# Transformer block: windowed attention with sinks, gated FFN, final RMS norm

A Trainium2 kernel in Tile, and a series of changes to it. Each change is traced through the code, then its result is given.

Each fp32 matmul operand is split into a high and a low float32r part, and TensorE accumulates the partial products of these parts in PSUM. Python generators wrapped in `Stream` advance the projection matmuls a few steps at a time between the stages of 32 attention units, and `att_iter` runs scores, softmax, transposes and values of neighbouring units in a software pipeline. Later matmuls advance a `Queue` whose ticks release norms, sums and weight splits. SBUF rows rotate through the tags `xa`, `xb` and `wbc`, weights through `raw` and `wc`, and PSUM tiles through the tags `g` and `a` with four slots each. Semaphores are generated from the recorded tile accesses, so code order and slot counts decide what waits for what.

## The inputs

The reference program's inputs, by name, type and shape:

~~~text
x: float32 [1, 1024, 1024]
norm_mix: float32 [1, 1024]
norm_ffn: float32 [1, 1024]
swa_w_in: float32 [1, 1024, 1536]
swa_sinks: float32 [1, 16]
swa_w_out: float32 [1, 1024, 1024]
moba_w_in: float32 [0, 1024, 1536]
moba_w_out: float32 [0, 1024, 1024]
gla_w_in: float32 [0, 1024, 3088]
gla_w_decay_up: float32 [0, 16, 512]
gla_b_decay: float32 [0, 512]
gla_out_norm: float32 [0, 256]
gla_w_out: float32 [0, 1024, 1024]
hgrn_w_in: float32 [0, 1024, 4096]
hgrn_lb_logits: float32 [1, 1024]
hgrn_out_norm: float32 [0, 128]
hgrn_w_out: float32 [0, 1024, 1024]
ffn_w_gate_up: float32 [1, 1024, 5632]
ffn_w_down: float32 [1, 2816, 1024]
final_norm: float32 [1024]
~~~

## The kernel

This version passes the check below. Parts that the changes do not touch are left out, as marked.

~~~python
from contextlib import ExitStack
import numpy as np
import concourse.bass as bass
import concourse.tile as tile
from concourse import mybir
from concourse._compat import with_exitstack
from concourse.masks import make_identity
F32 = mybir.dt.float32
F32R = mybir.dt.float32r
AF = mybir.ActivationFunctionType
ALU = mybir.AluOpType
PSUM = bass.MemoryType.PSUM
DRAM = bass.MemoryType.DRAM
P = 128
T = 1024
D = 1024
NT = T // P
NK = D // P
HD = 64
NH = 16
NKV = 4
G = NH // NKV
FF = 2816
NF = FF // P
EPS = 1e-6
NEG = -3.0e38
# ... lines 27 to 40 left out
):
# ... lines 42 to 48 left out
    def f(ap):
        return ap.bitcast(F32)
    def split(hi, lo, src, hi_eng, lo_eng):
        if hi_eng is nc.scalar:
            nc.scalar.activation(hi, src, AF.Copy)
        else:
            hi_eng.tensor_copy(hi, src)
        lo_eng.tensor_tensor(lo, src, f(hi), ALU.subtract)
    const = ctx.enter_context(tc.tile_pool(name="const", bufs=1))
    hpool = ctx.enter_context(tc.tile_pool(name="hpool", bufs=1))
    rows = ctx.enter_context(tc.tile_pool(name="rows", bufs=1, side="right", reuse_waits="tile"))
    wp = ctx.enter_context(tc.tile_pool(name="wp", bufs=3, side="right"))
    dram = ctx.enter_context(tc.tile_pool(name="scratch", bufs=1, space=DRAM))
    psg = ctx.enter_context(tc.tile_pool(name="psum_g", bufs=4, space=PSUM))
    psa = ctx.enter_context(tc.tile_pool(name="psum_a", bufs=4, space=PSUM))
    ident = const.tile([P, P], F32, name="ident")
    small = const.tile([P, 2 + 3 * NH + 8], F32, name="small")
    sink_bc, sink_sc, nslope = (small[:, 2 + i * NH : 2 + (i + 1) * NH] for i in range(3))
    qscale = small[:, 2 + 3 * NH :]
    HH = hpool.tile([P, 4, 2, NK, 2 * P], F32R, name="HH")
    q_dram = [[dram.tile([P, 4, G, P], F32, name=f"qs_{i}_{kv}") for kv in range(NKV)] for i in range(2)]
    x2_dram = [dram.tile([P, D], F32, name=f"x2s_{t}") for t in range(NT)]
    act_dram = [dram.tile([P, T], F32, name=f"act_{c}") for c in range(NF)]
    def hslot(t):
        return HH[:, t // 2], (t % 2) * P
    def o_slot(n, p):
        off = (n % 2) * P
        return HH[:, n // 2, :, p * G : (p + 1) * G, off : off + P]
    def row(name, tag):
        return rows.tile([P, D], F32, tag=tag, name=name, bufs={"xa": 4, "xb": 2, "wbc": 1}[tag])
    def stats(name):
        return rows.tile([P, 4], F32, tag="ssq", name=name, bufs=4)
    class Norm:
        def __init__(self, t, xt, w_row, key):
            self.t, self.xt, self.w_row, self.key = t, xt, w_row, key
        def scale(self, halves=False):
            key = f"{self.key}_{self.t}"
            self.xn = row(f"xn_{key}", "xb")
            ssq = stats(f"ssq_{key}")
            if halves:
                h = D // 2
                nc.scalar.activation(self.xn[:, :h], self.xt[:, :h], AF.Square, accum_out=ssq[:, 0:1])
                nc.vector.scalar_tensor_tensor(
                    self.xn[:, h:], self.xt[:, h:], 1.0, self.xt[:, h:], ALU.mult, ALU.mult, accum_out=ssq[:, 3:4]
                )
                nc.gpsimd.tensor_tensor(ssq[:, 0:1], ssq[:, 0:1], ssq[:, 3:4], ALU.add)
            else:
                nc.scalar.activation(self.xn, self.xt, AF.Square, accum_out=ssq[:, 0:1])
            nc.gpsimd.tensor_scalar(ssq[:, 1:2], ssq[:, 0:1], 1.0 / D, EPS, ALU.mult, ALU.add)
            nc.gpsimd.tensor_tensor(ssq[:, 2:3], ssq[:, 1:2], small[:, 0:1], ALU.pow)
            self.r = ssq[:, 2:3]
        def apply(self, parts=1):
            w = D // parts
            for i in range(parts):
                s = slice(i * w, i * w + w)
                nc.vector.scalar_tensor_tensor(
                    self.xn[:, s], self.xt[:, s], self.r, self.w_row[:, s], ALU.mult, ALU.mult
                )
        def transpose(self):
            self.pts = []
            for b in range(2):
                pt = psa.tile([P, 4, P], F32, tag="a", name=f"pt_{self.key}_{self.t}_{b}")
                for i in range(4):
                    k = 4 * b + i
                    nc.tensor.transpose(pt[:, i, :], self.xn[:, k * P : (k + 1) * P], ident)
                self.pts.append(pt)
        def store(self):
            slot, off = hslot(self.t)
            for b in range(2):
                hi = slot[:, 0, 4 * b : 4 * b + 4, off : off + P]
                lo = slot[:, 1, 4 * b : 4 * b + 4, off : off + P]
                split(hi, lo, self.pts[b], nc.scalar, nc.vector)
    class Weights:
        def __init__(self):
            self.jobs, self.nl, self.ns, self.lo = [], 0, 0, {}
            self.target, self.held = 0, False
        def add(self, key, shape, loader, lo_eng, alloc=None):
            alloc = alloc or (lambda shape, name: wp.tile(shape, F32R, tag="wc", name=name, bufs=3))
            self.jobs.append((key, shape, loader, lo_eng, alloc))
        def load(self, upto):
            while self.nl < min(upto, len(self.jobs)):
                key, shape, loader, _, _ = self.jobs[self.nl]
                raw = wp.tile([P] + shape, F32, tag="raw", name=f"raw_{key}", bufs=3)
                loader(raw)
                self.lo[self.nl] = raw
                self.nl += 1
        def split(self, upto):
            while self.ns < min(upto, len(self.jobs)):
                self.load(self.ns + 1)
                key, shape, _, lo_eng, alloc = self.jobs[self.ns]
                w = alloc([P, 2] + shape, f"wc_{key}")
                split(w[:, 0], w[:, 1], self.lo[self.ns], nc.scalar, lo_eng)
                self.lo[self.ns] = w
                self.ns += 1
                self.load(self.ns + 3)
        def want(self, upto):
            self.target = max(self.target, upto)
            if not self.held:
                self.split(self.target)
        def get(self, i):
            self.split(i + 1)
            return self.lo[i]
    W = Weights()
    def cols(src, c0, cn=P):
        def go(raw):
            nc.sync.dma_start(raw, src[:, c0 : c0 + cn].rearrange("(k p) n -> p k n", p=P))
        return go
    def wo_rows(c, nh, raw):
        p, g = c // G, c % G
        for par in range(2):
            r0 = ((2 * p + par) * G + g) * HD
            nc.sync.dma_start(
                raw[par * HD : (par + 1) * HD],
                w_out[r0 : r0 + 2 * HD, nh * 512 : nh * 512 + 512].rearrange("(c d) n -> d c n", d=HD),
            )
    for half in range(2):
        for i in range(10):
            c0 = D + i * P if i < 2 else (i - 2) * P
            W.add(f"c{half}_{i}", [NK, P], cols(w_in, c0), nc.gpsimd)
    def add_wo(key, c, nh, eng, alloc=None):
        jobs[key, c // 2] = len(W.jobs)
        W.add(f"{key}_{nh}_{c}", [2, 512], lambda raw: wo_rows(c, nh, raw), eng, alloc)
    jobs = {}
    for nh in range(2):
        for c in range(0, 8, 2):
            add_wo(f"o0{nh}", c, nh, nc.gpsimd)
    for key, engs in (("oA", (nc.gpsimd, nc.gpsimd)), ("oB", (nc.vector, nc.gpsimd))):
        for c in range(0, 8, 2):
            for nh in range(2):
                add_wo(f"{key}{nh}", c, nh, engs[nh])
    class Stream:
        def __init__(self, gen):
            self.gen, self.late, self.done = gen, [], False
        def tick(self):
            ready = [e for e in self.late if e[0] <= 0]
            self.late = [[e[0] - 1, e[1]] for e in self.late if e[0] > 0]
            for e in ready:
                e[1]()
        def run(self, n):
            for _ in range(n):
                try:
                    delayed = next(self.gen)
                except StopIteration:
                    self.done = True
                    break
                if delayed:
                    self.late.append([6, delayed])
                self.tick()
        def finish(self):
            while not self.done:
                self.run(1)
            for e in self.late:
                e[1]()
            self.late = []
# ... lines 203 to 214 left out
    vpool_cm = tc.tile_pool(name="vpool", bufs=1)
    vpool = vpool_cm.__enter__()
    VV = vpool.tile([P, NT, 2, 4, HD], F32R, name="VV")
    kpool_cm = tc.tile_pool(name="kpool", bufs=1, side="right")
    kpool = kpool_cm.__enter__()
    KH = kpool.tile([P, NKV, T], F32R, name="KH")
    KL = kpool.tile([P, NKV, T], F32R, name="KL")
    early_cm = tc.tile_pool(name="early", bufs=1)
    early = early_cm.__enter__()
    new_qst = [lambda name: early.tile([P, 2, 4, P], F32R, tag="qst", name=name, bufs=2)]
    def slope(h):
        return float(np.exp2(np.float32(-8.0 * (h + 1) / NH)))
    def qkv_steps(half):
        for i in range(10):
            ts_ = slice(half * 512, half * 512 + 512)
            j = half * 10 + i
            wc = W.get(j)
            ps = psg.tile([P, 512], F32, tag="g", name=f"pc_{half}_{i}")
            def evac(i=i, ps=ps, ts_=ts_):
                if i < 2:
                    for par in range(2):
                        r = slice(par * HD, par * HD + HD)
                        r2 = slice((1 - par) * HD, (1 - par) * HD + HD)
                        kv = 2 * i + par
                        nc.scalar.activation(KH[r, kv, ts_], ps[r], AF.Copy)
                        nc.vector.tensor_tensor(KL[r, kv, ts_], ps[r], f(KH[r, kv, ts_]), ALU.subtract)
                        nc.sync.dma_start(f(KH[r2, kv, ts_]), f(KH[r, kv, ts_]))
                        nc.sync.dma_start(f(KL[r2, kv, ts_]), f(KL[r, kv, ts_]))
                    return
                kv, gp = (i - 2) // 2, (i - 2) % 2
                qst = new_qst[0](f"qst_{half}_{i}")
                pv = ps.rearrange("p (n q) -> p n q", n=4)
                qsc = qscale[:, i - 2 : i - 1]
                nc.scalar.activation(qst[:, 0], pv, AF.Copy, scale=qsc)
                nc.vector.scalar_tensor_tensor(qst[:, 1], pv, qsc, f(qst[:, 0]), ALU.mult, ALU.subtract)
                for gi in range(2):
                    src = f(qst[gi * HD : (gi + 1) * HD])
                    for hl in range(2):
                        row = hl if kv % 2 == 0 else 1 - hl
                        dst = q_dram[half][kv][row * HD : (row + 1) * HD, :, gp * 2 + gi]
                        nc.sync.dma_start(dst, src[:, hl])
            yield from gemm_steps(ps, wc, half, lambda j=j: W.want(j + 3), evac)
# ... lines 257 to 259 left out
    def load_x(t):
        xts[t] = row(f"x_{t}", "xa")
        nc.sync.dma_start(xts[t], x[t * P : (t + 1) * P, :])
    wbc = row("wbc_mix", "wbc")
    wv = early.tile([P, 2, NK, 256], F32R, name="wv")
    wv_raw = [wp.tile([P, 4, 256], F32, tag="raw", name=f"wv_raw_{i}", bufs=3) for i in range(2)]
    def load_wv(k2):
        nc.sync.dma_start(
            wv_raw[k2],
            w_in[k2 * 512 : k2 * 512 + 512, 1280:1536].rearrange("(k p) n -> p k n", p=P),
        )
# ... lines 271 to 281 left out
    warm = psa.tile([P, 4, P], F32, tag="a", name="warm")
# ... lines 283 to 285 left out
    def wv_hi(k2):
        s = slice(4 * k2, 4 * k2 + 4)
        nc.scalar.activation(wv[:, 0, s], wv_raw[k2], AF.Copy)
    def wv_lo(k2, eng):
        s = slice(4 * k2, 4 * k2 + 4)
        eng.tensor_tensor(wv[:, 1, s], wv_raw[k2], f(wv[:, 0, s]), ALU.subtract)
    vps = {}
    def v_mm(t, part, order):
        slot, off = hslot(t)
        if part == 0:
            vps[t] = psg.tile([P, 4, HD], F32, tag="g", name=f"pv_{t}")
        seq = [(0, hl, 4 * kh + k) for kh in range(2) for hl in range(2) for k in range(4)]
        seq += [(1, 0, k) for k in range(NK)]
        for n, (wl, hl, k) in list(enumerate(seq))[order]:
            nc.tensor.matmul(
                vps[t], slot[:, hl, k, off : off + P], wv[:, wl, k], start=(n == 0), stop=(n == 3 * NK - 1)
            )
    def v_evac(t):
        vt = VV[:, t].rearrange("p a (b c) d -> p a b c d", b=2)
        pv = vps[t].rearrange("p (a b) d -> p a b d", a=2)
        for par in range(2):
            nc.scalar.activation(vt[:, :, par, par, :], pv[:, :, par, :], AF.Copy)
        for par in range(2):
            nc.vector.tensor_tensor(
                vt[:, :, par, 1 - par, :], pv[:, :, par, :], f(vt[:, :, par, par, :]), ALU.subtract
            )
    def n_scale(t, **k):
        norms[t] = Norm(t, xts[t], wbc, "a")
        norms[t].scale(**k)
    n_scale(0, halves=True)
    nc.vector.tensor_copy(wv[:, 0, :4], wv_raw[0])
    norms[0].apply(parts=2)
    load_x(4)
    norms[0].transpose()
    wv_lo(0, nc.gpsimd)
    n_scale(1)
    norms[0].store()
# ... lines 323 to 327 left out
    for t in range(1, 4):
        cut = 16 if t == 1 else 12
        v_mm(t - 1, 0, slice(0, cut))
        norms[t].transpose()
        norms[t].store()
        n_scale(t + 2)
        norms[t + 1].apply()
        if t + 5 < NT:
            load_x(t + 5)
        v_mm(t - 1, 1, slice(cut, 24))
        v_evac(t - 1)
        if t > 1:
            W.split(t - 1)
    v_mm(3, 0, slice(0, 24))
    v_evac(3)
    for b in range(8):
        for gi in range(2):
            nc.gpsimd.memset(qscale[gi * HD : (gi + 1) * HD, b : b + 1], HD**-0.5 / slope(2 * b + gi))
    for h in range(NH):
        nc.gpsimd.memset(nslope[:, h : h + 1], -slope(h))
    s0 = Stream(qkv_steps(0))
    for t in range(4, NT):
        s0.run(12)
        norms[t].transpose()
        norms[t].store()
        if t + 2 < NT:
# ... lines 354 to 356 left out
        s0.run(12)
        v_mm(t, 0, slice(0, 24))
        s0.run(4)
        v_evac(t)
    early_cm.__exit__(None, None, None)
    att_cm = tc.tile_pool(name="att", bufs=2)
    att = att_cm.__enter__()
    new_qst[0] = lambda name: row(name, "xa").bitcast(F32R).rearrange("p (a n q) -> p a n q", a=2, n=4)
    dist = att.tile([P, 2 * P], F32, name="dist", bufs=1)
    junk = att.tile([P, 512], mybir.dt.bfloat16, name="junk", bufs=1)
    def make_tables():
        nc.gpsimd.iota(
            dist, [[-1, 2 * P]], base=P, channel_multiplier=1, allow_small_or_imprecise_dtypes=True
        )
        nc.gpsimd.affine_select(dist, dist, [[-1, 2 * P]], ALU.is_ge, -NEG, base=P, channel_multiplier=1)
        nc.gpsimd.affine_select(dist, dist, [[1, 2 * P]], ALU.is_gt, -NEG, base=0, channel_multiplier=-1)
        for h in range(NH):
            nc.gpsimd.tensor_scalar(
                sink_sc[:, h : h + 1], sink_bc[:, h : h + 1], 1.0 / slope(h), 0.0, ALU.mult, ALU.add
            )
    class Unit:
        def __init__(self, u):
            self.n, self.kv = u // NKV, u % NKV
            self.key = f"{self.n}_{self.kv}"
            self.p, self.par = self.kv // 2, self.kv % 2
            self.rows = slice(self.par * HD, self.par * HD + HD)
            self.orow = slice((1 - self.par) * HD, (1 - self.par) * HD + HD)
            self.b0 = 0 if self.n else P
        def load(self):
            self.qt = att.tile([P, G, P], F32R, tag="qt", name=f"qt_{self.key}", bufs=2)
            nc.sync.dma_start(f(self.qt), q_dram[self.n // 4][self.kv][:, self.n % 4])
        def scores(self):
            n, kv, b0, key = self.n, self.kv, self.b0, self.key
            w0 = max(n - 1, 0) * P
            win = slice(w0, w0 + 2 * P)
            nw = 2 * P - b0
            self.tt = att.tile([P, G, 2 * P], F32, tag="t", name=f"t_{key}", bufs=3)
            self.st = att.tile([P, 6, G], F32, tag="st", name=f"st_{key}", bufs=4)
            st = self.st
            for gp in range(2):
                ps = psa.tile([P, 2, 2 * P], F32, tag="a", name=f"s_{key}_{gp}")
                for i in range(2):
                    g = gp * 2 + i
                    nc.tensor.matmul(ps[:, i], self.qt[:, g], KH[:, kv, win], start=True, stop=False)
                    nc.tensor.matmul(ps[:, i], self.qt[:, g], KL[:, kv, win], start=False, stop=True)
                gs = slice(gp * 2, gp * 2 + 2)
                for i in range(2):
                    g = gp * 2 + i
                    h = kv * G + g
                    nc.vector.tensor_tensor_reduce(
                        self.tt[:, g, b0:], ps[:, i, :nw], dist[:, b0:], scale=1.0,
                        scalar=sink_sc[:, h : h + 1], op0=ALU.subtract, op1=ALU.max, accum_out=st[:, 0, g : g + 1],
                    )
                hs = slice(kv * G + gp * 2, kv * G + gp * 2 + 2)
                nc.vector.tensor_tensor(st[:, 1, gs], st[:, 0, gs], nslope[:, hs], ALU.mult)
        def exps(self):
            st, b0 = self.st, self.b0
            for g in range(G):
                nc.scalar.activation(
                    self.tt[:, g, b0:], self.tt[:, g, b0:], AF.Exp, bias=st[:, 1, g : g + 1],
                    scale=slope(self.kv * G + g),
                    accum_out=st[:, 3, g : g + 1],
                )
            sk = sink_bc[:, self.kv * G : (self.kv + 1) * G]
            nc.gpsimd.tensor_tensor(st[:, 2], sk, st[:, 1], ALU.add)
            nc.scalar.activation(st[:, 4], st[:, 2], AF.Exp)
        def normalise(self):
            st, b0 = self.st, self.b0
            nc.vector.tensor_tensor(st[:, 5], st[:, 3], st[:, 4], ALU.add)
            nc.vector.reciprocal(st[:, 2], st[:, 5])
            for g in range(G):
                nc.gpsimd.tensor_scalar(
                    self.tt[:, g, b0:], self.tt[:, g, b0:], st[:, 2, g : g + 1], 0.0, ALU.mult, ALU.add
                )
        def transpose(self):
            self.pts, self.prs = [], []
            for b in (0, 1) if self.n else (1,):
                pt = psa.tile([P, G, P], F32, tag="a", name=f"pt_{self.key}_{b}")
                for g in range(G):
                    nc.tensor.transpose(pt[:, g], self.tt[:, g, b * P : (b + 1) * P], ident)
                self.pts.append((pt, b))
        def split_p(self):
            for pt, b in self.pts:
                pr = att.tile([P, 2, G, P], F32R, tag="pr", name=f"pr_{self.key}_{b}", bufs=3)
                split(pr[:, 0], pr[:, 1], pt, nc.scalar, nc.vector)
                self.prs.append((pr, self.n - 1 + b))
        def values(self):
            self.po = psa.tile([P, G, P], F32, tag="a", name=f"po_{self.key}")
            cnt = 0
            for pr, blk in self.prs:
                for hl in range(2):
                    nc.tensor.matmul(
                        self.po,
                        VV[:, blk, self.p].rearrange("p (a b) d -> p a b d", a=2)[:, self.par],
                        pr[:, hl],
                        start=(cnt == 0),
                        stop=(cnt == 2 * len(self.prs) - 1),
                    )
                    cnt += 1
        def store_hi(self):
            slot = o_slot(self.n, self.p)
            nc.scalar.activation(slot[self.rows, 0], self.po[self.rows], AF.Copy)
        def store_lo(self):
            slot = o_slot(self.n, self.p)
            rows, orow = self.rows, self.orow
            nc.vector.tensor_tensor(slot[rows, 1], self.po[rows], f(slot[rows, 0]), ALU.subtract)
            nc.vector.tensor_tensor(slot[rows, 1], f(slot[rows, 1]), self.po[orow], ALU.add)
    units = [Unit(u) for u in range(32)]
    make_tables()
    nrun = 0
    while not s0.done:
        s0.run(6)
        if nrun == 4:
            units[0].load()
        nrun += 1
    s0.finish()
    class Queue:
        def __init__(self):
            self.now, self.at = 0, []
        def put(self, when, step):
            self.at.append((self.now + when, len(self.at), step))
        def tick(self):
            self.now += 1
            ready = [e for e in self.at if e[0] <= self.now]
            self.at = [e for e in self.at if e[0] > self.now]
            for e in sorted(ready, key=lambda e: e[:2]):
                e[2]()
        def flush(self):
            while self.at:
                self.tick()
    def v4(ap):
        return ap.rearrange("p (k n) -> p k n", k=4)
    xr, xn, st2 = {}, {}, {}
    def load_rows(t):
        xr[t] = xn[t] = row(f"xr_{t}", "xb" if t in (4, 5) else "xa")
        st2[t] = stats(f"ssq_b_{t}")
        nc.sync.dma_start(xr[t], x[t * P : (t + 1) * P, :])
    def add_x(t, nh, ps):
        s = slice(nh * 512, nh * 512 + 512)
        nc.vector.tensor_tensor(xr[t][:, s], ps, xr[t][:, s], ALU.add)
    def square(t, nh, ps):
        s = slice(nh * 512, nh * 512 + 512)
        nc.scalar.activation(ps if t > 5 else junk, xr[t][:, s], AF.Square, accum_out=st2[t][:, nh : nh + 1])
        if nh:
            nc.scalar.dma_start(x2_dram[t], xr[t])
    def rstd(t):
        st = st2[t]
        nc.gpsimd.tensor_scalar(st[:, 2:3], st[:, 0:1], 1.0 / D, EPS, ALU.mult, ALU.add)
        nc.gpsimd.tensor_scalar(st[:, 3:4], st[:, 1:2], 1.0 / D, st[:, 2:3], ALU.mult, ALU.add)
        nc.gpsimd.tensor_tensor(st[:, 2:3], st[:, 3:4], small[:, 0:1], ALU.pow)
    def apply(t):
        if t > 5:
            xn[t] = row(f"xn_b_{t}", "xa")
        nc.vector.scalar_tensor_tensor(xn[t], xr[t], st2[t][:, 2:3], wbc, ALU.mult, ALU.mult)
    def n_block(j, b):
        lo, up = slice(0, 512), slice(512, 1024)
        rows_, s = {"al": (0, lo), "au": (0, up), "bu": (1, up), 1: (0, lo), 3: (1, lo), 2: (1, up), 4: (0, up)}[b]
        src = t2_rows(j) if b == 2 else xn[2 * j + rows_][:, s]
        n = slice(j * P, j * P + P)
        a_, b_ = slice(0, P), slice(P, 2 * P)
        dst = {
            "al": lambda: HH[:, j, :, :4, a_], "au": lambda: HH[:, j, :, 4:, a_], "bu": lambda: HH[:, j, :, 4:, b_],
            3: lambda: HH[:, j, :, :4, b_], 1: lambda: HT[5][:, :, :, n], 2: lambda: HT[6][:, :, :, n],
            4: lambda: HT[4][:, :, :, n],
        }[b]()
        pt = psa.tile([P, 4, P], F32, tag="a", name=f"pt_b_{j}_{b}")
# ... lines 523 to 527 left out
    def n_low(j, b):
        dst, pt = lows.pop((j, b))
        nc.vector.tensor_tensor(dst[:, 1], pt, f(dst[:, 0]), ALU.subtract)
    def n_both(j, b):
        n_block(j, b)
        n_low(j, b)
    def t2_rows(j):
        return (xr[6] if j == 3 else xn[2 * j + 1])[:, 512:]
    def n_sum(j, b, eng):
        xa, xb = xn[2 * j], xn[2 * j + 1]
        al, au, bl, bu, t2 = xa[:, :512], xa[:, 512:], xb[:, :512], xb[:, 512:], t2_rows(j)
        dst, p, q = {1: (al, bl, al), 3: (bl, bu, bl), 2: (t2, bu, al), 4: (au, au, t2)}[b]
        eng.tensor_tensor(dst, p, q, ALU.subtract)
    extra = {}
    def att_iter(i, stream, per):
        a, b, c, d = (units[i - k] if 0 <= i - k < 32 else None for k in range(4))
        if i + 1 < 32:
            units[i + 1].load()
        n0 = per // 3
        n1 = (per - n0) // 2
        def more(k):
            for fn in extra.get((i, k), ()):
                fn()
        W.held = True
        if a:
            a.scores()
        if d:
            d.store_lo()
        more(0)
        stream.run(n0)
        if a:
            a.exps()
        if b:
            b.transpose()
        if a:
            a.normalise()
        if b:
            b.split_p()
        more(1)
        W.split(W.target)
        stream.run(n1)
        if c:
            c.values()
            c.store_hi()
        more(2)
        stream.run(per - n0 - n1)
        W.held = False
    s1 = Stream(qkv_steps(1))
    for i in range(16):
        att_iter(i, s1, 15)
    s1.finish()
    def wo_step_mm(pss, wt, half, c, nh, ci):
        p, g = c // G, c % G
        n = 0
        for i in range(4):
            o = o_slot(4 * half + i, p)
            for a, b in ((0, 0), (0, 1), (1, 0)):
                nc.tensor.matmul(
                    pss[i], o[:, a, g], wt[:, b, ci], start=(c == 0 and n % 3 == 0), stop=(c == 7 and n % 3 == 2)
                )
                n += 1
                yield n
    def out0_steps():
        for nh in range(2):
            pss = [psg.tile([P, 512], F32, tag="g", name=f"mo_0_{nh}_{i}") for i in range(4)]
            for c2 in range(4):
                j = 20 + nh * 4 + c2
                wt = W.get(j)
                for ci in range(2):
                    c = 2 * c2 + ci
                    for n in wo_step_mm(pss, wt, 0, c, nh, ci):
                        t = n // 3 - 1
                        if ci == 0 and n == 8:
                            W.want(j + 3)
                        if c == 3 and nh == 0 and n % 3 == 0:
                            load_rows(t)
                        if c == 7 and n % 3 == 0:
                            add_x(t, nh, pss[t])
                            yield lambda t=t, nh=nh, ps=pss[t]: square(t, nh, ps)
                        else:
                            yield None
        load_rows(4)
        load_rows(5)
        pss = [psg.tile([P, 512], F32, tag="g", name=f"mo_1_{i}") for i in range(4)]
        for c2 in range(4):
            for nh in range(2):
                j = 28 + c2 * 2 + nh
                wt = W.get(j)
                for ci in range(2):
                    c = 2 * c2 + ci
                    for i in range(2):
                        o = o_slot(4 + i, c // G)
                        ps = pss[2 * i + nh]
                        for n, (a, b) in enumerate(((0, 0), (0, 1), (1, 0))):
                            nc.tensor.matmul(
                                ps, o[:, a, c % G], wt[:, b, ci],
                                start=(c == 0 and n == 0), stop=(c == 7 and n == 2),
                            )
                            if ci == 0 and i == 1 and n == 1:
                                W.want(j + 3)
                            if c == 7 and n == 2:
                                add_x(4 + i, nh, ps)
                                yield lambda i=i, nh=nh, ps=ps: square(4 + i, nh, ps)
                            else:
                                yield None
    raw_jobs, raws = [], {}
    class Raw:
        n = 0
        @staticmethod
        def load(upto):
            while Raw.n < min(upto, len(raw_jobs)):
                key, go = raw_jobs[Raw.n]
                raws[key] = gp.tile([P, 1024], F32, tag="raw", name="raw_" + "_".join(map(str, key)), bufs=5)
                go(raws[key])
                Raw.n += 1
        @staticmethod
        def done(key):
            raws.pop(key)
            Raw.freed += 1
            Raw.load(Raw.freed + 5)
        freed = 0
    def add_raw_gu(g, kh):
        c0 = (g % 2) * FF + (g // 2) * 2 * P
        def go(raw):
            src = w_gu[kh * 512 : kh * 512 + 512, c0 : c0 + 2 * P]
            nc.sync.dma_start(raw.rearrange("p (k n) -> p k n", k=4), src.rearrange("(k p) n -> p k n", p=P))
        raw_jobs.append((("g", g, kh), go))
    def add_raw_act(c):
        raw_jobs.append((("a", c), lambda raw: nc.sync.dma_start(raw, act_dram[c])))
    def add_raw_dn(c):
        raw_jobs.append((("d", c), lambda raw: nc.sync.dma_start(raw, w_dn[c * P : (c + 1) * P, :])))
    NG = NF
    for g in range(NG):
# ... lines 661 to 666 left out
    wbc = None
    def ev(i, k, *fns):
        extra.setdefault((i, k), []).extend(fns)
    def load_wbc():
        nonlocal wbc
        wbc = row("wbc_ffn", "wbc")
        nc.sync.dma_start(wbc, norm_ffn[0].partition_broadcast(P))
    def swap_gp():
        nonlocal gp
        kpool_cm.__exit__(None, None, None)
        gp = ctx.enter_context(tc.tile_pool(name="gp", bufs=1, side="right", reuse_waits="tile"))
    gp = None
    ev(17, 0, load_wbc)
    ev(30, 0, lambda: rstd(0), lambda: rstd(1))
    ev(30, 1, lambda: apply(0))
    ev(30, 2, lambda: apply(1))
    ev(31, 0, lambda: rstd(2), lambda: rstd(3))
    ev(31, 1, lambda: apply(2))
    ev(31, 2, lambda: apply(3))
    ev(32, 0, swap_gp, lambda: n_both(0, "al"))
    ev(32, 1, lambda: n_both(0, "au"))
    ev(32, 2, lambda: n_both(0, "bu"))
    ev(33, 0, lambda: n_both(1, "al"))
    ev(33, 1, lambda: n_both(1, "au"), lambda: Raw.load(1))
    ev(33, 2, lambda: n_both(1, "bu"))
    for b in (1, 3, 2, 4):
        ev(33, 1, lambda b=b: n_sum(0, b, nc.gpsimd))
        ev(34, 1, lambda b=b: n_sum(1, b, nc.gpsimd))
    ev(34, 1, lambda: Raw.load(2))
    for i in range(16, 35):
        att_iter(i, s2, 15)
    s2.finish()
    att_cm.__exit__(None, None, None)
    vpool_cm.__exit__(None, None, None)
    ht_cm = tc.tile_pool(name="ht", bufs=1, reuse_waits="tile")
    ht = ht_cm.__enter__()
    HT = {i: ht.tile([P, 2, 4, 512], F32R, name=f"HT{i}") for i in (6, 5, 4)}
    def moving(i, hl, k, j0, j1):
        if i in HT:
            return v4(HT[i][:, hl, k])[:, j0:j1]
        par, k0 = {1: (0, 0), 2: (0, 4), 3: (1, 4), 7: (1, 0)}[i]
        return HH[:, j0:j1, hl, k0 + k, par * P : par * P + P]
    ws_made, ws_pair = 0, None
    W_LAST = len(W.jobs)
    ob_done = 0
    def new_ws(name):
        nonlocal ws_made, ws_pair
        m = ws_made % 9
        ws_made += 1
        if m < 3:
            return wp.tile([P, 2, 4, P], F32R, tag="raw", name=f"ws_{name}", bufs=3)
        if m % 2:
            ws_pair = wp.tile([P, 2, 2, 4, P], F32R, tag="wc", name=f"ws2_{name}", bufs=3)
            return ws_pair[:, 0]
        return ws_pair[:, 1]
    def ws_free(a):
        m = a % 9
        last = a - 9 if m < 3 or m % 2 == 0 else a - 8
        if last >= 0:
            return seq[last] in done
        return W.ns >= W_LAST - 2 + a if a < 3 else ob_done >= W_LAST - 2 + (a - 3) // 2
# ... lines 728 to 737 left out
    def new_sum(g, i):
        sums[g, i] = gp.tile([P, 4, P], F32, tag="sum", name=f"sum_{g}_{i}", bufs=4)
        return sums[g, i]
    def prep(item):
# ... lines 742 to 745 left out
        def blk(r, j):
            return v4(raws[lk if r == 0 else hk])[:, :, j * P : j * P + P]
        def tt(i, a, b, op):
            def go():
                x, y = a(), b()
                nc.gpsimd.tensor_tensor(new_sum(g, i), x, y, op)
            made.add((g, i))
            steps.append(go)
# ... lines 754 to 765 left out
        def hi():
            ws[item] = w = new_ws(name)
            nc.scalar.activation(w[:, 0], src(), AF.Copy)
        def lo():
            w = ws[item]
            nc.vector.tensor_tensor(w[:, 1], src(), f(w[:, 0]), ALU.subtract)
            if i == 7:
                Raw.done(lk)
            if i == 3:
                Raw.done(hk)
# ... lines 776 to 778 left out
    def prep_more(n, spread):
        nonlocal nprep
        while n and nprep < len(seq) and ws_free(nprep):
            steps = prep(seq[nprep])
            for i, st in enumerate(steps):
                Q.put(1 + i * spread // len(steps), st)
            nprep += 1
            n -= 1
    Q = Queue()
    banks, p1s, us, gates, ups = {}, {}, {}, {}, {}
    def act_tile(g, f_):
        kp, u = g // 2, g % 2
        store = ups if u else gates
        if (kp, f_) not in store:
            store[kp, f_] = row(f"{'up' if u else 'gate'}_{kp}_{f_}", "xb" if u else "xa")
        return store[kp, f_]
    def finish(g, f_, half, ps=None):
        kp, u = g // 2, g % 2
        s = slice(half * 512, half * 512 + 512)
        gate = gates[kp, f_] if u else act_tile(g, f_)
        if u == 0:
            nc.scalar.activation(gate[:, s], gate[:, s] if ps is None else ps, AF.Silu)
            return
        if ps is None:
            nc.gpsimd.tensor_tensor(gate[:, s], gate[:, s], ups[kp, f_][:, s], ALU.mult)
        else:
            nc.vector.tensor_tensor(gate[:, s], gate[:, s], ps, ALU.mult)
        acts[kp, f_] = acts.get((kp, f_), 0) + 1
        if acts[kp, f_] == 2:
            nc.sync.dma_start(act_dram[2 * kp + f_], gate)
    acts = {}
    def after(g, i):
        def p1():
            p1s[g] = gp.tile([P, 512], F32, tag="p1", name=f"p1_{g}", bufs=1)
            nc.scalar.activation(p1s[g], banks[g, "A"], AF.Copy)
        def u(n):
            if n == 0:
                us[g] = row(f"u_{g}", "wbc")
            nc.vector.tensor_tensor(us[g][:, n * 512 : n * 512 + 512], banks[g, "B"], p1s[g], ALU.add)
        def c(bank, n, f_, half):
            dst = act_tile(g, f_)[:, half * 512 : half * 512 + 512]
            nc.vector.tensor_tensor(dst, banks[g, bank], us[g][:, n * 512 : n * 512 + 512], ALU.add)
# ... lines 821 to 843 left out
    BANK = {1: ("A", psg, "g"), 2: ("A", psg, "g"), 6: ("B", psa, "a"), 7: ("B", psa, "a"),
            5: ("C", psg, "g"), 3: ("C", psg, "g"), 4: ("D", psa, "a")}
    def product(part, g, i):
        letter, pool, tag = BANK[i]
        first = i not in (2, 7, 3)
        if first and part != "l":
            banks[g, letter] = pool.tile([P, 512], F32, tag=tag, name=f"gu_{g}_{letter}")
# ... lines 851 to 853 left out
        for k in range(4):
            for wl, hl in ((0, 0), (0, 1), (1, 0)):
                nc.tensor.matmul(
                    v4(ps)[:, j0:j1], w[:, wl, k], moving(i, hl, k, j0, j1),
                    start=(first and part != "l" and n == 0), stop=(n == 11), skip_group_check=True,
                )
                n += 1
                Q.tick()
    opss = [psg.tile([P, 512], F32, tag="g", name=f"mo_2_{i}") for i in range(4)]
    def o_mm(i, c, nh, wt):
        o = o_slot(6 + i, c // G)
        for n, (a, b) in enumerate(((0, 0), (0, 1), (1, 0))):
            nc.tensor.matmul(
                opss[2 * i + nh], o[:, a, c % G], wt[:, b, c % 2],
                start=(c == 0 and n == 0), stop=(c == 7 and n == 2),
            )
            Q.tick()
    def o_products():
        nonlocal ob_done
        for c2 in range(3):
            for nh in range(2):
                j = 36 + 2 * c2 + nh
                wt = W.get(j)
                for ci in range(2):
                    for i in range(2):
                        o_mm(i, 2 * c2 + ci, nh, wt)
                        if ci == 0 and i == 1:
                            W.want(j + 3)
                ob_done = j + 1
                prep_more(2, 8)
        wts = [W.get(42), W.get(43)]
        for i in range(2):
            for nh in range(2):
                for c in (6, 7):
                    o_mm(i, c, nh, wts[nh])
            prep_more(2, 8)
        ob_done = 44
    def at(when, fn, *a):
        Q.put(when, lambda: fn(*a))
    for j, when in ((0, (2, 6, 10, 14)), (1, (20, 24, 28, 32))):
        for b, w in zip((1, 3, 2, 4), when):
            at(w, n_both, j, b)
    at(1, rstd, 4)
    at(2, rstd, 5)
    at(8, apply, 4)
    at(16, apply, 5)
    at(18, load_rows, 6)
    at(19, load_rows, 7)
    at(24, Raw.load, 3)
    at(44, Raw.load, 4)
    at(64, Raw.load, 5)
    for b, w in (("al", 36), ("au", 40), ("bu", 44), (1, 50), (2, 56), (3, 62), (4, 68)):
        at(w, n_both, 2, b)
    for b, w in ((1, 45), (3, 46), (2, 47), (4, 48)):
        at(w, n_sum, 2, b, nc.vector if b < 3 else nc.gpsimd)
    for i, nh, w in ((0, 0, 80), (0, 1, 86), (1, 0, 92), (1, 1, 98)):
        at(w, add_x, 6 + i, nh, opss[2 * i + nh])
        at(w + 2, square, 6 + i, nh, opss[2 * i + nh])
    at(89, rstd, 6)
    at(101, rstd, 7)
    at(99, apply, 6)
    at(106, apply, 7)
    at(108, n_both, 3, "al")
    at(111, n_both, 3, "au")
    at(119, n_sum, 3, 1, nc.vector)
    at(120, n_block, 3, "bu")
    at(121, n_sum, 3, 3, nc.gpsimd)
    at(121, n_sum, 3, 2, nc.vector)
    at(122, n_low, 3, "bu")
    at(123, n_sum, 3, 4, nc.vector)
    for b, w in ((1, 126), (2, 131), (3, 136), (4, 141)):
        at(w, n_both, 3, b)
    slots = {}
    def h_slot(par, k0):
        return [HH[:, j, :, k0 : k0 + 4, par * P : par * P + P] for j in range(4)]
    slots[1], slots[2], slots[4], slots[5] = h_slot(0, 0), h_slot(0, 4), h_slot(1, 0), h_slot(1, 4)
    def d_steps(c, j):
        key = ("a" if j < 2 else "d", c)
        def src():
            return v4(raws[key][:, (j % 2) * 512 : (j % 2) * 512 + 512])
        def hi():
            if c in (0, 3):
                slots.setdefault(c % 7, []).append(new_ws(f"d_{c}_{j}"))
            nc.scalar.activation(slots[c % 7][j][:, 0], src(), AF.Copy)
        def lo():
            w = slots[c % 7][j]
            nc.vector.tensor_tensor(w[:, 1], src(), f(w[:, 0]), ALU.subtract)
            if j % 2:
                Raw.done(key)
        return [hi, lo]
    D_FIRST = {
# ... lines 945 to 947 left out
    def d_prep(left):
        for c, j in D_FIRST[left]:
            for i, st in enumerate(d_steps(c, j)):
                Q.put(1 + 3 * i, st)
# ... lines 952 to 964 left out
    accp = ctx.enter_context(tc.tile_pool(name="accp", bufs=1, reuse_waits="tile"))
    acc = [accp.tile([P, D], F32, name=f"acc_{t}") for t in range(NT)]
    slots[6] = [accp.tile([P, 2, 4, P], F32R, name=f"dx_{i}") for i in range(4)]
# ... lines 968 to 999 left out
    def final_store(t):
        nc.vector.tensor_tensor(acc[t], acc[t], wbc, ALU.mult)
        nc.scalar.activation(acc[t], acc[t], AF.Copy, scale=fin[t][0][:, 2:3])
        nc.sync.dma_start(out[t * P : (t + 1) * P, :], acc[t])
    ROUNDS = (3, 3, 4, 3, 3, 3, 3)
    c0 = 0
    for r, size in enumerate(ROUNDS):
# ... lines 1007 to 1012 left out
        for t in range(NT):
            for nh in range(2):
                pool, tag = (psg, "g") if nh else (psa, "a")
                ps = pool.tile([P, 512], F32, tag=tag, name=f"d_{r}_{t}_{nh}")
                s = slice(nh * 512, nh * 512 + 512)
                n = 0
                for c in cs:
                    sl = slots[c % 7]
                    a_, d_ = sl[t % 2], sl[2 + nh]
                    for a, b in ((0, 0), (0, 1), (1, 0)):
# ... lines 1023 to 1027 left out
                        Q.tick()
                def add(r=r, t=t, nh=nh, s=s, ps=ps):
                    nc.vector.tensor_tensor(acc[t][:, s], ps, acc[t][:, s], ALU.add)
                    if r == len(ROUNDS) - 1:
                        final_norm(t, nh)
# ... lines 1033 to 1038 left out
_INS = [
    "x", "norm_mix", "norm_ffn", "swa_w_in", "swa_sinks", "swa_w_out", "ffn_w_gate_up", "ffn_w_down", "final_norm",
]
_OUTS = [((1, 1024, 1024), "float32")]
def kernel(**inputs):
# ... lines 1044 to 1050 left out
    for name in _INS:
        a = _np.ascontiguousarray(inputs[name])
        arrays[f"in_{name}_dram"] = a
        args.append(nc.dram_tensor(f"in_{name}_dram", a.shape, _mybir.dt.from_np(a.dtype), kind="ExternalInput").ap())
    for i, (shape, dtype) in enumerate(_OUTS):
        dt = _mybir.dt.from_np(_np.dtype(dtype))
        args.append(nc.dram_tensor(f"out_{i}_dram", shape, dt, kind="ExternalOutput").ap())
# ... lines 1058 to 1062 left out
~~~

## The check

Each version is built for the chip and then run in the instruction-level simulator with its race detector on. The run must end, and the outputs must be finite and agree with the reference within bounds. A version can fail by a data race (a PSUM bank conflict among them), a semaphore race, a deadlock, NaN or inf, wrong values, a read of memory that it has not written, or a refusal by the build. The simulator fills memory that was never written with NaN and refuses most reads of bytes that still belong to an earlier tile. Tile gives a tile its slot at its first write; tiles of one tag take their slots in the order in which the code first writes them, while other ready work may be reordered; a deadlock over slots is found when the kernel is built.

## Change 1, to the kernel above

~~~diff
--- before.py
+++ after.py
@@ -690,8 +690,9 @@
     ev(33, 1, lambda: n_both(1, "au"), lambda: Raw.load(1))
     ev(33, 2, lambda: n_both(1, "bu"))
     for b in (1, 3, 2, 4):
-        ev(33, 1, lambda b=b: n_sum(0, b, nc.gpsimd))
-        ev(34, 1, lambda b=b: n_sum(1, b, nc.gpsimd))
+        eng = nc.vector if b < 3 else nc.gpsimd
+        ev(33, 1, lambda b=b, eng=eng: n_sum(0, b, eng))
+        ev(34, 1, lambda b=b, eng=eng: n_sum(1, b, eng))
     ev(34, 1, lambda: Raw.load(2))
     for i in range(16, 35):
         att_iter(i, s2, 15)
~~~

For pairs 0 and 1, the change moves the `n_sum` calls for blocks 1 and 2 from `nc.gpsimd` to `nc.vector`, leaving blocks 3 and 4 on `nc.gpsimd`. Two things are to be checked: whether the in-place chain over `al`, `bl`, `bu` and `au` stays ordered across both engines, and whether each deferred lambda keeps the `eng` of its own `b`.

`n_sum` issues one subtraction per call. For j = 0 and 1 `t2_rows(j)` is `bu`, so the order 1, 3, 2, 4 gives `al = bl - al`, `bl = bu - bl`, `bu = bu - al`, `au = au - bu`, on VectorE, GpSimd, VectorE, GpSimd. The sum of block 3 overwrites the `bl` that block 1's reads, block 2's overwrites the `bu` that block 3's reads, and block 4's reads the `bu` that block 2's writes. Accesses are recorded in code order and a semaphore is generated for each such edge, so every edge keeps its wait. `n_both(0, ...)` in iteration 32 and `n_both(1, ...)` in 33 are issued before their pair's sums at (33, 1) and (34, 1).

`eng` is set in the loop body and bound by `lambda b=b, eng=eng:` when each lambda is made. The calls come later, from `more(1)`, with VectorE for 1 and 2 and GpSimd for 3 and 4. All operands are SBUF rows starting on partition 0, which both engines reach, so the sums keep their values.

Verdict: it passes the check.

Result: the version passed the check.

## Change 2, to the kernel above

~~~diff
--- before.py
+++ after.py
@@ -554,6 +554,8 @@
         if d:
             d.store_lo()
         more(0)
+        if i > 27:
+            W.split(W.target)
         stream.run(n0)
         if a:
             a.exps()
@@ -570,6 +572,8 @@
             c.values()
             c.store_hi()
         more(2)
+        if i > 27:
+            W.split(W.target)
         stream.run(per - n0 - n1)
         W.held = False
     s1 = Stream(qkv_steps(1))
~~~

The change adds two further `W.split(W.target)` calls to each `att_iter` with `i` above 27, one after `more(0)` and one after `more(2)`. Two things are to be checked: whether every matmul reading a `wc` slot's earlier weights is issued before a split reuses that slot, and whether the `raw` loads that `W.split` triggers find slots whose readers are already issued.

`tag="wc"` has three slots, so the split of job k takes the slot of job k - 3. `W.split(W.target)` stops at the target, which `W.want(j + 3)` raises inside the steps of job j. The highest job split is j + 2, in the slot of job j - 1, and `wt = W.get(j)` is reached only after the last matmul of job j - 1. Job 27 runs in steps 168 to 191 and raises the target to 30 at step 175, in iteration 27. The new call after `more(0)` of iteration 28 splits job 29 into the slot of job 26, whose matmuls ended at step 167.

The `raw` tag of `wp` also has three slots. After each split, `self.load(self.ns + 3)` loads through job ns + 2, which takes the slot of job ns - 1. Both readers of that tile, the ScalarE copy and the `lo_eng` subtraction, were issued by the `split` call just above. With job 29 split, job 32 loads into its slot. Everything that a split or load waits for stands earlier in the code.

Verdict: it passes the check.

Result: the version passed the check.

## Change 3, to the kernel above

~~~diff
--- before.py
+++ after.py
@@ -496,7 +496,7 @@
         nc.vector.tensor_tensor(xr[t][:, s], ps, xr[t][:, s], ALU.add)
     def square(t, nh, ps):
         s = slice(nh * 512, nh * 512 + 512)
-        nc.scalar.activation(ps if t > 5 else junk, xr[t][:, s], AF.Square, accum_out=st2[t][:, nh : nh + 1])
+        nc.scalar.activation(ps, xr[t][:, s], AF.Square, accum_out=st2[t][:, nh : nh + 1])
         if nh:
             nc.scalar.dma_start(x2_dram[t], xr[t])
     def rstd(t):
~~~

The change makes `square` write its elementwise result into `ps` for every row tile, where tiles up to 5 used `junk`. Two things are to be checked: whether each delayed `square` is issued before a later `psg` tile's first matmul takes the slot of its `ps`, and whether `junk`, still allocated in `att`, may remain without any write.

For the first `nh`, `add_x` runs at steps 86, 89, 92 and 95, counted from 0, and each `square` six ticks later, at 92, 95, 98 and 101. Iteration 22 runs steps 90 to 104. The second `nh` takes the four `g` slots again: tile 0 from step 96, tile 1 from step 99. Each `square` stands before the matmul that takes its slot, but `ps` is now freed by ScalarE, and `b.split_p()` of unit 21 stands between steps 94 and 95.

`pr` has three slots. Unit 20 holds two and unit 21's first tile the third, so unit 21's second copy on ScalarE waits for `c.values()` of unit 20, which follows step 99. `square(1, ...)` is behind that copy, and `tc.manual_schedule()` makes ScalarE issue its instructions in the order in which the kernel wrote them. The step 99 matmul waits for `square(1, ...)`, and `c.values()` is behind that matmul on TensorE. The circle is closed.

`junk` is harmless: a tile takes its slot at its first write, and it now has none.

Verdict: it deadlocks.

Result: the version deadlocked.

~~~text
DeadlockException: Deadlock detected!
Tile mo_0_1_1_2764 (needed by I-2771, InstMatmult from kernel.py::585) is waiting for a slot of tag 'g' of pool 'psum_g' (bufs=4); all of that tag's slots are held by mo_0_0_1_2256, mo_0_0_2_2257, mo_0_0_3_2258, mo_0_1_0_2763.
Tile pr_5_1_1_2757 (needed by I-2758, InstActivation from kernel.py::53) is waiting for a slot of tag 'pr' of pool 'att' (bufs=3); all of that tag's slots are held by pr_5_0_0_2673, pr_5_0_1_2676, pr_5_1_0_2754.
Tile raw_oA1_1_0_2842 (needed by I-2843, InstDMACopy from kernel.py::160) is waiting for a slot of tag 'raw' of pool 'wp' (bufs=3); all of that tag's slots are held by raw_o01_1_4_2445, raw_o01_1_6_2605, raw_oA0_0_0_2682.
If the tiles on a line above must be live at the same time, raise bufs= for their tag or give some of them another tag.
[cut]
~~~

## Change 4, on top of change 1

This one passes the check and is taken as given; a later change starts from it.

~~~diff
--- before.py
+++ after.py
@@ -172,7 +172,7 @@
     for nh in range(2):
         for c in range(0, 8, 2):
             add_wo(f"o0{nh}", c, nh, nc.gpsimd)
-    for key, engs in (("oA", (nc.gpsimd, nc.gpsimd)), ("oB", (nc.vector, nc.gpsimd))):
+    for key, engs in (("oA", (nc.vector, nc.gpsimd)), ("oB", (nc.vector, nc.gpsimd))):
         for c in range(0, 8, 2):
             for nh in range(2):
                 add_wo(f"{key}{nh}", c, nh, engs[nh])
@@ -383,8 +383,12 @@
             self.orow = slice((1 - self.par) * HD, (1 - self.par) * HD + HD)
             self.b0 = 0 if self.n else P
         def load(self):
-            self.qt = att.tile([P, G, P], F32R, tag="qt", name=f"qt_{self.key}", bufs=2)
-            nc.sync.dma_start(f(self.qt), q_dram[self.n // 4][self.kv][:, self.n % 4])
+            if self.kv % 2 == 0:
+                both = row(f"qt_{self.key}", "xb")
+                for u in (self, units[self.n * NKV + self.kv + 1]):
+                    o = u.par * G * P
+                    u.qt = both[:, o : o + G * P].bitcast(F32R).rearrange("p (g q) -> p g q", g=G)
+                    nc.sync.dma_start(f(u.qt), q_dram[u.n // 4][u.kv][:, u.n % 4])
         def scores(self):
             n, kv, b0, key = self.n, self.kv, self.b0, self.key
             w0 = max(n - 1, 0) * P
@@ -466,7 +470,7 @@
     nrun = 0
     while not s0.done:
         s0.run(6)
-        if nrun == 4:
+        if nrun == 8:
             units[0].load()
         nrun += 1
     s0.finish()
@@ -541,8 +545,8 @@
     extra = {}
     def att_iter(i, stream, per):
         a, b, c, d = (units[i - k] if 0 <= i - k < 32 else None for k in range(4))
-        if i + 1 < 32:
-            units[i + 1].load()
+        if i + 2 < 32:
+            units[i + 2].load()
         n0 = per // 3
         n1 = (per - n0) // 2
         def more(k):
@@ -606,8 +610,6 @@
                             yield lambda t=t, nh=nh, ps=pss[t]: square(t, nh, ps)
                         else:
                             yield None
-        load_rows(4)
-        load_rows(5)
         pss = [psg.tile([P, 512], F32, tag="g", name=f"mo_1_{i}") for i in range(4)]
         for c2 in range(4):
             for nh in range(2):
@@ -683,7 +685,7 @@
     ev(31, 0, lambda: rstd(2), lambda: rstd(3))
     ev(31, 1, lambda: apply(2))
     ev(31, 2, lambda: apply(3))
-    ev(32, 0, swap_gp, lambda: n_both(0, "al"))
+    ev(32, 0, lambda: load_rows(4), lambda: load_rows(5), swap_gp, lambda: n_both(0, "al"))
     ev(32, 1, lambda: n_both(0, "au"))
     ev(32, 2, lambda: n_both(0, "bu"))
     ev(33, 0, lambda: n_both(1, "al"))
~~~

## Change 5, to the kernel above

~~~diff
--- before.py
+++ after.py
@@ -383,8 +383,12 @@
             self.orow = slice((1 - self.par) * HD, (1 - self.par) * HD + HD)
             self.b0 = 0 if self.n else P
         def load(self):
-            self.qt = att.tile([P, G, P], F32R, tag="qt", name=f"qt_{self.key}", bufs=2)
-            nc.sync.dma_start(f(self.qt), q_dram[self.n // 4][self.kv][:, self.n % 4])
+            if self.kv % 2 == 0:
+                both = row(f"qt_{self.key}", "xb")
+                for u in (self, units[self.n * NKV + self.kv + 1]):
+                    o = u.par * G * P
+                    u.qt = both[:, o : o + G * P].bitcast(F32R).rearrange("p (g q) -> p g q", g=G)
+                    nc.sync.dma_start(f(u.qt), q_dram[u.n // 4][u.kv][:, u.n % 4])
         def scores(self):
             n, kv, b0, key = self.n, self.kv, self.b0, self.key
             w0 = max(n - 1, 0) * P
~~~

The change makes each even unit's `load` fetch two units' queries into one `xb` row instead of a `qt` tile per unit. Two things are to be checked: whether the last query pairs can get `xb` slots alongside the `load_rows(4)` and `load_rows(5)` in `out0_steps`, and whether `q_dram[0][1]` is written before `units[0].load()` at `nrun == 4` reads it.

The tag `xb` has two slots. With `units[i + 1].load()`, the pair of units 28 and 29 is fetched at i = 27 and the pair of units 30 and 31 at i = 29. `out0_steps` reaches `load_rows(4)` and `load_rows(5)` after 192 steps, 15 an iteration from i = 16, so in iteration 28. The `xb` rows are thus first written in the order units 28/29, `xr[4]`, `xr[5]`, units 30/31. `xr[4]` takes the slot left after unit 27's scores and `xr[5]` the one left after unit 29's.

The last pair then needs one of these two rows back. `add_x(4, ...)` first comes at step 272, in iteration 34, and `n_block(2, ...)` later takes `xn[4]` and `xn[5]`, the same rows, as `src` for a `psa` tile of tag `a`. Tiles of that tag are first written in code order, behind the score tiles of unit 30, whose matmuls read the query row still waiting. Neither slot can free.

`q_dram[0][1]`, written by columns i = 4 and 5, is now read at `nrun == 4` too, but its contents matter only when a built kernel runs. The slot circle stops the build first.

Verdict: it deadlocks.

Result: the version deadlocked.

~~~text
DeadlockException: Deadlock detected!
Tile qt_7_2_3239 (needed by I-3240, InstDMACopy from kernel.py::391) is waiting for a slot of tag 'xb' of pool 'rows' (bufs=2); all of that tag's slots are held by xr_4_3224, xr_5_3227.
If the tiles on a line above must be live at the same time, raise bufs= for their tag or give some of them another tag.
  line 1062, in kernel: with _tile.TileContext(nc) as tc:
~~~

## Change 6, on top of change 4

~~~diff
--- before.py
+++ after.py
@@ -62,9 +62,9 @@
     psg = ctx.enter_context(tc.tile_pool(name="psum_g", bufs=4, space=PSUM))
     psa = ctx.enter_context(tc.tile_pool(name="psum_a", bufs=4, space=PSUM))
     ident = const.tile([P, P], F32, name="ident")
-    small = const.tile([P, 2 + 3 * NH + 8], F32, name="small")
-    sink_bc, sink_sc, nslope = (small[:, 2 + i * NH : 2 + (i + 1) * NH] for i in range(3))
-    qscale = small[:, 2 + 3 * NH :]
+    small = const.tile([P, 2 + 2 * NH + 8], F32, name="small")
+    sink_bc, sink_neg = (small[:, 2 + i * NH : 2 + (i + 1) * NH] for i in range(2))
+    qscale = small[:, 2 + 2 * NH :]
     HH = hpool.tile([P, 4, 2, NK, 2 * P], F32R, name="HH")
     q_dram = [[dram.tile([P, 4, G, P], F32, name=f"qs_{i}_{kv}") for kv in range(NKV)] for i in range(2)]
     x2_dram = [dram.tile([P, D], F32, name=f"x2s_{t}") for t in range(NT)]
@@ -172,7 +172,7 @@
     for nh in range(2):
         for c in range(0, 8, 2):
             add_wo(f"o0{nh}", c, nh, nc.gpsimd)
-    for key, engs in (("oA", (nc.vector, nc.gpsimd)), ("oB", (nc.vector, nc.gpsimd))):
+    for key, engs in (("oA", (nc.vector, nc.vector)), ("oB", (nc.vector, nc.gpsimd))):
         for c in range(0, 8, 2):
             for nh in range(2):
                 add_wo(f"{key}{nh}", c, nh, engs[nh])
@@ -342,9 +342,7 @@
     v_evac(3)
     for b in range(8):
         for gi in range(2):
-            nc.gpsimd.memset(qscale[gi * HD : (gi + 1) * HD, b : b + 1], HD**-0.5 / slope(2 * b + gi))
-    for h in range(NH):
-        nc.gpsimd.memset(nslope[:, h : h + 1], -slope(h))
+            nc.gpsimd.memset(qscale[gi * HD : (gi + 1) * HD, b : b + 1], -(HD**-0.5) / slope(2 * b + gi))
     s0 = Stream(qkv_steps(0))
     for t in range(4, NT):
         s0.run(12)
@@ -370,10 +368,7 @@
         )
         nc.gpsimd.affine_select(dist, dist, [[-1, 2 * P]], ALU.is_ge, -NEG, base=P, channel_multiplier=1)
         nc.gpsimd.affine_select(dist, dist, [[1, 2 * P]], ALU.is_gt, -NEG, base=0, channel_multiplier=-1)
-        for h in range(NH):
-            nc.gpsimd.tensor_scalar(
-                sink_sc[:, h : h + 1], sink_bc[:, h : h + 1], 1.0 / slope(h), 0.0, ALU.mult, ALU.add
-            )
+        nc.gpsimd.tensor_scalar(sink_neg, sink_bc, -1.0, 0.0, ALU.mult, ALU.add)
     class Unit:
         def __init__(self, u):
             self.n, self.kv = u // NKV, u % NKV
@@ -403,26 +398,22 @@
                     g = gp * 2 + i
                     nc.tensor.matmul(ps[:, i], self.qt[:, g], KH[:, kv, win], start=True, stop=False)
                     nc.tensor.matmul(ps[:, i], self.qt[:, g], KL[:, kv, win], start=False, stop=True)
-                gs = slice(gp * 2, gp * 2 + 2)
                 for i in range(2):
                     g = gp * 2 + i
                     h = kv * G + g
                     nc.vector.tensor_tensor_reduce(
-                        self.tt[:, g, b0:], ps[:, i, :nw], dist[:, b0:], scale=1.0,
-                        scalar=sink_sc[:, h : h + 1], op0=ALU.subtract, op1=ALU.max, accum_out=st[:, 0, g : g + 1],
+                        self.tt[:, g, b0:], ps[:, i, :nw], dist[:, b0:], scale=slope(h),
+                        scalar=sink_neg[:, h : h + 1], op0=ALU.add, op1=ALU.min, accum_out=st[:, 0, g : g + 1],
                     )
-                hs = slice(kv * G + gp * 2, kv * G + gp * 2 + 2)
-                nc.vector.tensor_tensor(st[:, 1, gs], st[:, 0, gs], nslope[:, hs], ALU.mult)
         def exps(self):
             st, b0 = self.st, self.b0
             for g in range(G):
                 nc.scalar.activation(
-                    self.tt[:, g, b0:], self.tt[:, g, b0:], AF.Exp, bias=st[:, 1, g : g + 1],
-                    scale=slope(self.kv * G + g),
+                    self.tt[:, g, b0:], self.tt[:, g, b0:], AF.Exp, bias=st[:, 0, g : g + 1], scale=-1.0,
                     accum_out=st[:, 3, g : g + 1],
                 )
             sk = sink_bc[:, self.kv * G : (self.kv + 1) * G]
-            nc.gpsimd.tensor_tensor(st[:, 2], sk, st[:, 1], ALU.add)
+            nc.gpsimd.tensor_tensor(st[:, 2], sk, st[:, 0], ALU.add)
             nc.scalar.activation(st[:, 4], st[:, 2], AF.Exp)
         def normalise(self):
             st, b0 = self.st, self.b0
@@ -501,8 +492,10 @@
     def square(t, nh, ps):
         s = slice(nh * 512, nh * 512 + 512)
         nc.scalar.activation(ps if t > 5 else junk, xr[t][:, s], AF.Square, accum_out=st2[t][:, nh : nh + 1])
-        if nh:
-            nc.scalar.dma_start(x2_dram[t], xr[t])
+    def store_x2(t, *halves):
+        for nh in halves:
+            s = slice(nh * 512, nh * 512 + 512)
+            nc.sync.dma_start(x2_dram[t][:, s], xr[t][:, s])
     def rstd(t):
         st = st2[t]
         nc.gpsimd.tensor_scalar(st[:, 2:3], st[:, 0:1], 1.0 / D, EPS, ALU.mult, ALU.add)
@@ -625,7 +618,7 @@
                                 ps, o[:, a, c % G], wt[:, b, ci],
                                 start=(c == 0 and n == 0), stop=(c == 7 and n == 2),
                             )
-                            if ci == 0 and i == 1 and n == 1:
+                            if ci == 0 and i == 0 and n == 0:
                                 W.want(j + 3)
                             if c == 7 and n == 2:
                                 add_x(4 + i, nh, ps)
@@ -679,6 +672,9 @@
         gp = ctx.enter_context(tc.tile_pool(name="gp", bufs=1, side="right", reuse_waits="tile"))
     gp = None
     ev(17, 0, load_wbc)
+    for t in range(4):
+        ev(24, 2, lambda t=t: store_x2(t, 0))
+        ev(29, 2, lambda t=t: store_x2(t, 1))
     ev(30, 0, lambda: rstd(0), lambda: rstd(1))
     ev(30, 1, lambda: apply(0))
     ev(30, 2, lambda: apply(1))
@@ -879,9 +875,9 @@
                 wt = W.get(j)
                 for ci in range(2):
                     for i in range(2):
+                        if ci == 0 and i == 0:
+                            W.want(j + 3)
                         o_mm(i, 2 * c2 + ci, nh, wt)
-                        if ci == 0 and i == 1:
-                            W.want(j + 3)
                 ob_done = j + 1
                 prep_more(2, 8)
         wts = [W.get(42), W.get(43)]
@@ -896,6 +892,8 @@
     for j, when in ((0, (2, 6, 10, 14)), (1, (20, 24, 28, 32))):
         for b, w in zip((1, 3, 2, 4), when):
             at(w, n_both, j, b)
+    at(1, store_x2, 4, 0, 1)
+    at(2, store_x2, 5, 0, 1)
     at(1, rstd, 4)
     at(2, rstd, 5)
     at(8, apply, 4)
@@ -914,6 +912,8 @@
         at(w + 2, square, 6 + i, nh, opss[2 * i + nh])
     at(89, rstd, 6)
     at(101, rstd, 7)
+    at(100, store_x2, 6, 0, 1)
+    at(110, store_x2, 7, 0, 1)
     at(99, apply, 6)
     at(106, apply, 7)
     at(108, n_both, 3, "al")
~~~

The change negates the scores and takes a minimum, replaces the store in `square` with scheduled `store_x2` calls, and moves weight splits and `W.want` calls. Two things are to be checked: whether each `store_x2` follows its half's `add_x` and precedes any overwrite of `xr[t]`, and whether the signs of `qscale`, `dist`, `sink_neg` and the `AF.Exp` scale and bias agree.

For tiles 0 to 3, `add_x` of half 0 runs at steps 86 to 95 and of half 1 at steps 182 to 191. At 15 steps an iteration from i = 16 these are iterations 21 to 22 and 28. The stores come at (24, 2) and (29, 2), the first overwrite after the sums, `apply(0)`, at (30, 1). Tiles 4 and 5 are summed before `s2.finish()` returns, stored at ticks 1 and 2, and overwritten by `apply` at 8 and 16. Tiles 6 and 7 are summed by ticks 86 and 98 and stored at 100 and 110; `apply` writes new rows there, and `n_sum` overwrites part of `xr[6]` only at 121.

`qscale` is negative, `dist` is added and `slope(h)` is positive, so `self.tt` holds the negated logit, large and positive where masked. `ALU.min` starting from `sink_neg` leaves minus the maximum in `st[:, 0]`. `AF.Exp` with `scale=-1.0` and that bias gives exp(logit - maximum), and `sk` plus `st[:, 0]` treats the sink alike.

The moved `W.want(j + 3)` calls still follow `W.get(j)`, after job j - 1's matmuls.

Verdict: it passes the check.

Result: the version passed the check.
